# A change to a kernel

A Trainium2 kernel in raw Bass. Each change is traced through the code before it is run; then its result is given, and at the end why.

## The inputs

From the reference program:

~~~python
D_MODEL = 1024
BATCH = 1
SEQ = 512
DEPTH = 2
CHUNK = 64
N_MIXERS = 2
S5_GROUP = 16
S5_GROUPS = D_MODEL // S5_GROUP
S5_STATE = 64
S5_DT_MIN = 0.001
S5_DT_MAX = 0.1
S5_LAMBDA_RE_MAX = -1e-4
DA_HEADS = 8
DA_HEAD_DIM = D_MODEL // DA_HEADS // 2
DA_V_DIM = 2 * DA_HEAD_DIM
ROPE_THETA = 10000.0
Q_BLOCK = 128
MAX_POS_OFFSET = 65536
D_FF = 2816
CONV_WIDTH = 3
EPS = 1e-6
N_S5 = (DEPTH + 1) // 2
N_DA = DEPTH // 2
kernel_name = "hybrid_s5_diffattn_convffn_block"
~~~

The reference program's inputs, by name, type and shape:

~~~text
x: float32 [1, 512, 1024]
c: float32 [1, 1024]
positions: int32 [1, 512]
ada_w: float32 [2, 1024, 6144]
ada_b: float32 [2, 6144]
norm_g: float32 [2, 4, 1024]
s5_a_re: float32 [1, 64, 64]
s5_a_im: float32 [1, 64, 64]
s5_log_dt: float32 [1, 64]
s5_b_re: float32 [1, 64, 64, 16]
s5_b_im: float32 [1, 64, 64, 16]
s5_c_re: float32 [1, 64, 16, 64]
s5_c_im: float32 [1, 64, 16, 64]
s5_d: float32 [1, 1024]
s5_w_glu: float32 [1, 1024, 2048]
da_w_qkv: float32 [1, 1024, 3072]
da_w_o: float32 [1, 1024, 1024]
da_lq1: float32 [1, 64]
da_lk1: float32 [1, 64]
da_lq2: float32 [1, 64]
da_lk2: float32 [1, 64]
da_subln_g: float32 [1, 128]
ffn_w_in: float32 [2, 1024, 5632]
ffn_conv_w: float32 [2, 3, 5632]
ffn_conv_b: float32 [2, 5632]
ffn_w_out: float32 [2, 2816, 1024]
~~~

## The kernel

This version passes the check below. Parts that the changes do not touch are left out, as marked.

~~~python
import math
from contextlib import ExitStack
from functools import partial
import numpy as np
import concourse.bass as bass
from concourse import mybir
F32 = mybir.dt.float32
F32R = mybir.dt.float32r
I32 = mybir.dt.int32
ALU = mybir.AluOpType
ACT = mybir.ActivationFunctionType
AXX = mybir.AxisListType.X
P = 128
D = 1024
SEQ = 512
KT = D // P
UNIT = 2048
DFF = 2816
JT = DFF // P
EPS = 1e-6
CG = 16
GROUPS = D // CG
PAIRS = GROUPS // 2
BL = 8
NB = SEQ // BL
OCTS = 4
PO = PAIRS // OCTS
LAM_MAX = -1e-4
HEADS = 8
HD = 64
QT = SEQ // P
# ... lines 32 to 34 left out
N_GLU, N_FIN, N_FOUT, N_V, N_QK, N_WO = KT, JT, 12, 4, HEADS, 4
U_GLU = 0
U_FIN = (N_GLU, N_GLU + N_FIN + N_FOUT + N_V + N_QK + N_WO)
U_FOUT = (U_FIN[0] + N_FIN, U_FIN[1] + N_FIN)
U_V = U_FOUT[0] + N_FOUT
U_QK = U_V + N_V
U_WO = U_QK + N_QK
N_UNITS = U_FOUT[1] + N_FOUT
N_ADA_PE = 8
# ... lines 44 to 53 left out
def build(nc, a, out_t):
    ctx = ExitStack()
    with ctx:
# ... lines 57 to 66 left out
        def sem(name):
            return ctx.enter_context(nc.semaphore(name))
# ... lines 69 to 71 left out
        whi = at("whi", [P, 2, UNIT], F32R, w_at)
        wlo = at("wlo", [P, 2, UNIT], F32R, w_at + 2 * UNIT * 4)
# ... lines 74 to 76 left out
        hhi = at("hhi", [P, KT, SEQ], F32R, h_at)
        hlo = at("hlo", [P, KT, SEQ], F32R, h_at + KT * SEQ * 4)
# ... lines 79 to 81 left out
        y_late = at("y_late", [P, KT, SEQ], F32, h_at + KT * SEQ * 4)
# ... lines 83 to 134 left out
        ca = sb("ca", [P, 2, SEQ])
        cb = sb("cb", [P, 2, SEQ])
        sq = sb("sq", [P, 2, SEQ])
        ssum = sb("ssum", [P, SEQ])
# ... lines 139 to 145 left out
        modt = sb("modt", [P, 2, 48])
        ada_b = sb("ada_b", [P, 2, 48])
        norm_g = sb("norm_g", [P, 2, 4, KT])
        pre_a = sb("pre_a", [P, 4, KT])
        gate = sb("gate", [P, 4, KT])
# ... lines 151 to 153 left out
        col = sb("col", [P, 8])
# ... lines 155 to 160 left out
        psum = ctx.enter_context(nc.psum_tensor("psum", [P, 8, 512], F32))
        krows = nc.dram_tensor("toeplitz_rows", [D, (2 * BL - 1) * CG], F32).ap()
        raw_landed = [sem("raw_landed0"), sem("raw_landed1")]
        split_hi, split_lo, unit_done = sem("split_hi"), sem("split_lo"), sem("unit_done")
# ... lines 165 to 170 left out
        dve_step, act_step, pool_step = sem("dve_step"), sem("act_step"), sem("pool_step")
# ... lines 172 to 185 left out
        mod_psum, mod_ready = sem("mod_psum"), sem("mod_ready")
        umod_rhs, umod_psum, u_ready = sem("umod_rhs"), sem("umod_psum"), sem("u_ready")
        in_psum, in_read, hx_ready = sem("in_psum"), sem("in_read"), sem("hx_ready")
# ... lines 189 to 198 stand in the diff
        conv_step = sem("conv_step")
        v_copied = sem("v_copied")
        rope_arg, rope_sin, rope_table, lam_exp, lam_arg, lam_ready = (
# ... lines 202 to 216 left out
        def wait(eng, s, n):
            if isinstance(n, int) and n <= 0:
                return
            eng.wait_ge(s, n)
        def pairs(eng, lo, hi, body):
            with eng.Fori(0, (hi - lo) // 2) as i:
                for s in range(2):
# ... lines 224 to 229 stand in the diff
        block = ctx.enter_context(nc.Block())
        @block.sync
        def _(sp):
            sp.dma_start(s5s[:, 0:3, :], a["s5_par"]).then_inc(par_in, 16)
            sp.dma_start(bc_par[:], a["s5_bc"]).then_inc(bc_in, 16)
            sp.dma_start(u[:], a["x_blocks"].rearrange("p (g b) -> p g b", g=GROUPS)).then_inc(u_in, 16)
            def load_ada0(n):
                wait(sp, ada_used, n - 1)
                sp.dma_start(ada0_raw[:, n % 2, :], a["ada_w"][n]).then_inc(ada_landed[n % 2], 16)
            for n in range(N_ADA_PE):
                load_ada0(n)
            sp.wait_ge(k_ready, 1)
            sp.dma_start(krows.rearrange("(t p) k -> p t k", p=P), kpad[:]).then_inc(k_stored, 16)
            sp.wait_ge(k_stored, 16)
            def load_toeplitz(piece):
                wait(sp, y5_psum, piece - 1)
                for s in range(BL):
                    src = krows[2 * PO * CG * piece:2 * PO * CG * (piece + 1), CG * s:CG * s + BL * CG]
                    sp.dma_start(toep[piece % 2][CG * s:CG * (s + 1), :, :],
                                 src.rearrange("(g c) k -> c g k", c=CG)).then_inc(toep_in[piece % 2], 16)
            load_toeplitz(0)
            load_toeplitz(1)
            sp.wait_ge(ada_used, N_ADA_PE)
            for n in range(2):
                sp.dma_start(raw[:, n, :], a["units"][n]).then_inc(raw_landed[n], 16)
            for piece in range(2, OCTS):
                load_toeplitz(piece)
            sp.wait_ge(hx_ready, OCTS)
            sp.dma_start(x[:], a["x_t"].rearrange("(t p) s -> p t s", p=P)).then_inc(x_in, 16)
            def load_unit(n, s, half):
                sp.wait_ge(split_lo, n - 1)
                sp.dma_start(raw[:, s, :], a["units"][n]).then_inc(raw_landed[s], 16)
            def load_ada(m, s):
                wait(sp, ada_added, m - 1)
                sp.dma_start(ada_ring[:, s, :], a["ada_w"][m + N_ADA_PE]).then_inc(ada_landed[s], 16)
            sp.wait_ge(y5_psum, OCTS)
            load_ada(0, 0)
            load_ada(1, 1)
# ... lines 268 to 280 stand in the diff
            pairs(sp, U_V + 2, U_QK + 4, load_unit)
            def swap(h, s, half):
                sp.wait_ge(raw_copied, 2 * h + 2)
                if not isinstance(h, int) or h >= 1:
                    sp.wait_ge(qk_ready, 2 * h)
                for q in range(4):
                    sp.dma_start(qk_sw[32 * (q ^ 1):32 * (q ^ 1) + 32, :, :],
                                 qk_raw[32 * q:32 * q + 32, :, :]).then_inc(swapped, 16)
                load_unit(h + (U_QK + 4), s, None)
            swap(0, 0, None)
            swap(1, 1, None)
# ... lines 292 to 298 stand in the diff
        def _(pool):
            steps = [0]
            def link(ins):
                steps[0] += 1
                ins.then_inc(pool_step, 1)
                pool.wait_ge(pool_step, steps[0])
# ... lines 305 to 308 left out
            nc.gpsimd.memset(col[:, 0:1], 1.0 / D).then_inc(const_ready, 1)
            nc.gpsimd.memset(rot_c[:, :, 0], 1.0).then_inc(rot_init, 1)
            nc.gpsimd.memset(rot_s[:, :, 0], 0.0).then_inc(rot_init, 1)
            for q in range(8):
                pool.wait_ge(usq_ready, q + 1)
                if q == 0:
                    nc.gpsimd.tensor_copy(ssum[:], sq[:, 0, :]).then_inc(usq_added, 1)
                else:
                    pool.wait_ge(usq_added, q)
                    nc.gpsimd.tensor_tensor(ssum[:], ssum[:], sq[:, q % 2, :], ALU.add).then_inc(usq_added, 1)
# ... lines 319 to 324 left out
            for s in range(BL):
# ... lines 326 to 331 left out
                nc.gpsimd.tensor_tensor(lb_re[:, :, s, :], lb_re[:, :, s, :], ta, ALU.subtract).then_inc(lb_ready, 1)
# ... lines 333 to 337 left out
            while m < NB:
                n = min(m, NB - 1 - m)
                t = cb[:, :, :].rearrange("p a s -> p (a s)")[:, 0:PAIRS * n].rearrange("p (g b) -> p g b", b=n)
# ... lines 341 to 344 left out
                if n > 0:
                    link(nc.gpsimd.tensor_tensor(oc, ic, em_c, ALU.mult))
                    link(nc.gpsimd.tensor_tensor(t, is_, em_s, ALU.mult))
                    link(nc.gpsimd.tensor_tensor(oc, oc, t, ALU.subtract))
                    link(nc.gpsimd.tensor_tensor(os, ic, em_s, ALU.mult))
                    link(nc.gpsimd.tensor_tensor(t, is_, em_c, ALU.mult))
                    link(nc.gpsimd.tensor_tensor(os, os, t, ALU.add))
# ... lines 352 to 373 stand in the diff
                pairs(pool, lo, hi, body)
            pool.wait_ge(zt_psum, OCTS)
            for i in range(2):
                nc.gpsimd.memset(ada_acc[:, i, :], 0.0).then_inc(acc_clear, 1)
            add_squares(0)
# ... lines 379 to 392 stand in the diff
            nc.gpsimd.memset(maskw[0:1, 1, :], 1.0).then_inc(mask_ready, 1)
            def rope(h, s):
                for i in range(2):
                    pool.wait_ge(raw_copied, 2 * h + (i + 1))
                    if not isinstance(h, int) or h >= 2:
# ... lines 398 to 406 left out
            def o_low(h, s):
                pool.wait_ge(ot_hi, h + 1)
                nc.gpsimd.tensor_tensor(olo[:, h, :], cb[:, s, :], ohi[:, h, :].bitcast(F32),
                                        ALU.subtract).then_inc(ot_lo, 1)
# ... lines 411 to 414 left out
            def head(h, s, half):
                o_low(h - 4, s)
                rope(h - 1, 1 - s)
            pairs(pool, 4, HEADS, head)
            o_low(HEADS - 4, 0)
            rope(HEADS - 1, 1)
# ... lines 421 to 430 stand in the diff
            for i, (dst, name) in enumerate(((cond[:, 0, :], "c_cols"), (ada_b[:], "ada_b"),
                                             (norm_g[:], "norm_g"), (dskip[:], "d_cols"),
                                             (convp[:], "conv_par"), (sub_g[:], "sub_g"),
# ... lines 434 to 436 left out
            A(s5s[:, 3, :], s5s[:, 2, :], ACT.Tanh, scale=1.0 / 16).then_inc(tanh_ready, 1)
            act.wait_ge(small_in, 16 * 7)
            A(cond[:, 1, :], cond[:, 0, :], ACT.Silu).then_inc(cond_ready, 1)
            act.wait_ge(u_in, 16)
            uf = u[:, :, :].rearrange("p g b -> p (g b)")
            for q in range(8):
                wait(act, usq_added, q - 1)
                A(sq[:, q % 2, :], uf[:, SEQ * q:SEQ * (q + 1)], ACT.Square).then_inc(usq_ready, 1)
            act.wait_ge(tanh_arg, 1)
            A(s5s[:, 8, :], s5s[:, 6, :], ACT.Tanh, scale=0.5).then_inc(tanh_ready, 1)
            act.wait_ge(sine_arg, 1)
            A(s5s[:, 13:17, :], s5s[:, 9:13, :], ACT.Sin).then_inc(sine_ready, 1)
            act.wait_ge(k_psum, 1)
            act.wait_ge(kzero, 1)
            for b in range(2):
                A(kpad[:, 4 * b:4 * b + 4, (BL - 1) * CG:],
                  psum[:, 4 + b, :].rearrange("p (t k) -> p t k", t=4), ACT.Copy).then_inc(k_copied, 1)
            for t in range(16):
                act.wait_ge(inb_psum, t + 1)
                dst = (inb_re if t < 8 else inb_im)[:, 4 * (t % 8):4 * (t % 8) + 4, :]
                A(dst, psum[:, 2 + t % 2, :].rearrange("p (g k) -> p g k", g=4), ACT.Copy).then_inc(inb_ready, 1)
            def split_high(n, s, half):
                act.wait_ge(raw_landed[s], 16 * half + 16)
                if not isinstance(n, int) or n >= 2:
                    act.wait_ge(unit_done, n - 1)
                A(whi[:, s, :], raw[:, s, :], ACT.Copy).then_inc(split_hi, 1)
            def z_steps(piece):
                act.wait_ge(y5_psum, piece + 1)
                wait(act, zt_psum, piece)
                for b in range(2):
                    A(z[:, :, 4 * b:4 * b + 4, :].rearrange("p t g c -> p g t c"),
                      psum[:, 4 + b, :].rearrange("p (g t c) -> p g t c", g=4, t=BL),
                      ACT.Gelu_apprx_tanh).then_inc(z_ready, 1)
            def zt_steps(piece):
                for b in range(2):
                    act.wait_ge(zt_psum, piece + 1)
                    for g2 in range(2):
                        dst = hhi[:, 2 * piece + g2, :].rearrange("p (b t) -> p t b", t=BL)
                        src = psum[:, 2 + b, :].rearrange("p (t g b) -> p g t b", t=4, g=2)
                        ins = A(dst[:, 4 * b:4 * b + 4, :], src[:, g2], ACT.Copy)
                    ins.then_inc(zt_hi, 1)
            for piece in range(OCTS):
                z_steps(piece)
                zt_steps(piece)
# ... lines 481 to 516 stand in the diff
                    act.wait_ge(unit_done, j + (n0 + 1))
                    if not isinstance(j, int) or j >= 2:
                        act.wait_ge(g_lo, j + (g0 - 1))
                    for i, dst in enumerate((ca, cb)):
                        A(dst[:, s, :], psum[:, 2 * s + i, :], ACT.Identity,
                          scale=convp[:, layer, j, i, 2:3], bias=convp[:, layer, j, i, 3:4]).then_inc(tap2, 1)
                    split_high(j + (n0 + 2), s, half + n0 // 2 + 1)
                    act.wait_ge(conv_done, 2 * j + (2 * g0 + 1))
                    A(ca[:, s, :], ca[:, s, :], ACT.Gelu_apprx_tanh).then_inc(gelu_done, 1)
                    act.wait_ge(g_ready, j + (g0 + 1))
                    A(ghi[:, j, :], ca[:, s, :], ACT.Copy).then_inc(g_hi, 1)
                body(0, 0, 0)
# ... lines 529 to 540 stand in the diff
            n = U_V
            split_high(n + 2, 0, (n + 2) // 2)
            act.wait_ge(rope_arg, 1)
            A(sinb[:], sinb[:], ACT.Sin).then_inc(rope_sin, 1)
            A(cosb[:], cosb[:], ACT.Sin).then_inc(rope_sin, 1)
            act.wait_ge(lam_arg, 1)
            A(col[:, 3:5], col[:, 1:3], ACT.Exp).then_inc(lam_exp, 1)
            for m in range(1, N_V):
                split_high(n + m + 2, m % 2, (n + m + 2) // 2)
            def copy_projections(h, s):
                act.wait_ge(unit_done, h + (U_QK + 1))
                if not isinstance(h, int) or h >= 1:
                    act.wait_ge(cos_mul, 2 * h)
                    act.wait_ge(swapped, 64 * h)
                for i in range(2):
                    A(qk_raw[:, i, :], psum[:, 2 * s + i, :], ACT.Copy,
                      scale=HD ** -0.5 if i == 0 else 1.0).then_inc(raw_copied, 1)
            def half_high(h, s, half, part):
                n = h + (U_QK + 1)
                act.wait_ge(raw_landed[1 - s], 16 * (half + (U_QK // 2 + 1) + s))
                act.wait_ge(unit_done, n - 1)
# ... lines 562 to 564 left out
            def out_copy(h, s):
                act.wait_ge(ot_psum, h + 1)
                act.wait_ge(ot_lo, h + 1)
                A(cb[:, s, :], psum[:, 6, :], ACT.Copy, scale=sub_g[:, 0:1]).then_inc(ot_copied, 1)
            def out_high(h, s):
                act.wait_ge(ot_copied, h + 1)
                A(ohi[:, h, :], cb[:, s, :], ACT.Copy).then_inc(ot_hi, 1)
            def exps(h, qt):
# ... lines 573 to 576 left out
                for c in range(2):
                    ins = A(prob[:, pb, c, 0:width], psum[:, 4 + c, 0:width], ACT.Exp,
                            bias=stat[:, 8 * pb + 2 + c:8 * pb + 3 + c],
                            accum_out=stat[:, 8 * pb + 4 + c:8 * pb + 5 + c])
                    ins.then_inc(exp_done, 1)
            def turned(h, qt):
# ... lines 583 to 586 left out
                A(att_t[:, pb, 0:width], psum[:, 6, 0:width], ACT.Copy).then_inc(attt_copied, 1)
            def copy_output(h):
# ... lines 589 to 591 left out
                A(sq[:, 0, :], psum[:, 7, :], ACT.Square).then_inc(osq_done, 1)
                A(o_sb, psum[:, 7, :], ACT.Copy).then_inc(o_copied, 1)
# ... lines 594 to 620 left out
            head(2, 0, 1, first=True, older=False)
            head(3, 1, 1, older=False)
            pairs(act, 4, HEADS, head)
# ... lines 624 to 627 left out
            out_high(HEADS - 2, 0)
            copy_output(HEADS - 1)
            out_copy(HEADS - 1, 1)
# ... lines 631 to 639 stand in the diff
        @block.vector
        def _(dve):
            steps = [0]
            TT, TS, STT = nc.vector.tensor_tensor, nc.vector.tensor_scalar, nc.vector.scalar_tensor_tensor
            def count(ins):
                steps[0] += 1
                return ins.then_inc(dve_step, 1)
            def here():
                dve.wait_ge(dve_step, steps[0])
            def link(ins):
                count(ins)
# ... lines 651 to 766 left out
            nc.vector.tensor_reduce(us, ssum[:].rearrange("p (g b) -> p b g", g=8), AXX, ALU.add).then_inc(usum_ready, 1)
# ... lines 768 to 770 left out
            G = 2 * PO
# ... lines 772 to 800 left out
            dve.wait_ge(ada_used, N_ADA_PE)
# ... lines 802 to 808 left out
            for piece in range(OCTS):
                g = slice(G * piece, G * piece + G)
                for i, op in enumerate((ALU.mult, ALU.add)):
                    c0 = NB + GROUPS * i + G * piece
# ... lines 813 to 824 left out
            def split_low(n, s, half):
                dve.wait_ge(split_hi, n + 1)
                TT(wlo[:, s, :], raw[:, s, :], whi[:, s, :].bitcast(F32), ALU.subtract).then_inc(split_lo, 1)
            def zt_low(piece):
                for b in range(2):
                    dve.wait_ge(zt_hi, 2 * piece + b + 1)
                    for g2 in range(2):
                        src = psum[:, 2 + b, :].rearrange("p (t g b) -> p g t b", t=4, g=2)[:, g2]
                        dst = hlo[:, 2 * piece + g2, :].rearrange("p (b t) -> p t b", t=BL)
                        hi = hhi[:, 2 * piece + g2, :].bitcast(F32).rearrange("p (b t) -> p t b", t=BL)
                        ins = TT(dst[:, 4 * b:4 * b + 4, :], src, hi[:, 4 * b:4 * b + 4, :], ALU.subtract)
                    ins.then_inc(zt_lo, 1)
            for piece in range(OCTS):
# ... lines 838 to 859 left out
                wait(dve, y5_psum, piece - 1)
# ... lines 861 to 864 left out
                count(TT(hr, vr1, rc1, ALU.mult))
                count(TT(ta1, vn1, rs1, ALU.mult))
                count(TT(hn, vn1, rc1, ALU.mult))
                link(TT(tb1, vr1, rs1, ALU.mult))
                link(TT(hr, hr, ta1, ALU.add))
                TT(hn, hn, tb1, ALU.subtract).then_inc(hx_ready, 1)
# ... lines 871 to 874 left out
            for n in range(2):
                split_low(n, n, 0)
            def ada_step(m, e, k, slot):
                dve.wait_ge(ada_landed[e], 16 * k[1])
# ... lines 879 to 896 stand in the diff
                dve.wait_ge(rs_psum, stat_ + 1)
            def post_norm(r):
                spread_rsqrt(2 * r)
# ... lines 900 to 924 stand in the diff
                    for i, dst in enumerate((ca, cb)):
                        dve.wait_ge(tap2, 2 * j + (2 * g0 + i + 1))
                        STT(dst[:, s, 1:], psum[:, 2 * s + i, 0:SEQ - 1], convp[:, layer, j, i, 1:2],
                            dst[:, s, 1:], ALU.mult, ALU.add).then_inc(conv_step, 1)
                    for i, dst in enumerate((ca, cb)):
# ... lines 930 to 943 stand in the diff
                        pairs(dve, 4 * third, 4 * third + 4, partial(body, third=third))
                    pairs(dve, 12, 16, body)
                    dve.wait_ge(mod_psum, 5)
                    modulation(1, range(6))
                    signal(mod_ready)
                    pairs(dve, 16, JT, body)
# ... lines 950 to 966 stand in the diff
                    nc.vector.tensor_copy(v_sb[:, 2 * b:2 * b + 2, 256 * m:256 * m + 256],
                                          psum[:, 2 * (m % 2) + b, :].rearrange("p (t e) -> p t e", t=2)).then_inc(v_copied, 1)
            split_low(U_V + 2, 0, None)
# ... lines 970 to 979 left out
            nc.vector.tensor_reduce(col[:, 1:3], lp, AXX, ALU.add).then_inc(lam_arg, 1)
# ... lines 981 to 995 left out
            def combine(h, qt):
                pb, width = qt % 2, (qt + 1) * P
                st = stat[:, 8 * pb:8 * pb + 8]
                dve.wait_ge(exp_done, 8 * h + (2 * qt + 2))
                nc.vector.reciprocal(st[:, 6:8], st[:, 4:6]).then_inc(att_step, 1)
# ... lines 1001 to 1008 left out
            def head_norm(h):
# ... lines 1010 to 1031 left out
                TT(on[:], o_sb.rearrange("p (t e) -> p t e", t=QT),
                   d.unsqueeze(2).broadcast_to([P, QT, P]), ALU.mult).then_inc(on_ready, 1)
# ... lines 1034 to 1063 left out
            head(2, 0, None, first=True)
            head(3, 1, None)
            pairs(dve, 4, HEADS, head)
            head(HEADS, 0, None)
            head(HEADS + 1, 1, None, split=False)
            for _ in head_norm(HEADS - 1):
                pass
# ... lines 1071 to 1081 stand in the diff
        def _(pe):
            M = nc.tensor.matmul
            def ada_unit(n, s):
                pe.wait_ge(ada_landed[s], 16 * (n // 2) + 16)
                for f in range(2):
                    for k in range(KT):
                        ins = M(psum[:, 7, 2 * n + f:2 * n + f + 1],
# ... lines 1089 to 1091 left out
            def reduce_acc(slot, col0):
                for f in range(THIRD):
                    ins = M(psum[:, 7, col0 + f:col0 + f + 1], ada_acc[:, slot, P * f:P * f + P],
# ... lines 1095 to 1114 left out
            M(psum[:, 6, NB:NB + 2 * GROUPS], sel16[:].rearrange("p t c -> p (t c)"),
              ca[:, 0, 0:2 * GROUPS], start=True, stop=True).then_inc(umod_psum, 1)
            pe.wait_ge(lb_ready, 2 * BL)
            for t in range(16):
                wait(pe, inb_ready, t - 1)
# ... lines 1120 to 1125 left out
            def inputs(piece):
                pe.wait_ge(u_ready, piece + 1)
                wait(pe, in_read, piece)
# ... lines 1129 to 1136 left out
            def outputs(piece):
                pe.wait_ge(toep_in[piece % 2], 16 * BL * (piece // 2 + 1))
                wait(pe, z_ready, 2 * piece)
# ... lines 1140 to 1152 left out
            def back(piece):
                pe.wait_ge(z_ready, 2 * piece + 2)
                wait(pe, zt_lo, 2 * piece)
# ... lines 1156 to 1165 left out
            def gemm_step(s, step, hi, lo, n_cols=None):
                half, k = divmod(step, KT)
                w = slice(P * step, P * step + P)
                out = psum[:, 2 * s + half, :]
                M(out, whi[:, s, w], hi[:, k, :], start=(k == 0), stop=False)
                M(out, whi[:, s, w], lo[:, k, :], start=False, stop=False)
# ... lines 1172 to 1181 stand in the diff
                    pe.wait_ge(y_ready, i - 1)
                gemm(i, s, hhi, hlo)
            pe.wait_ge(zt_lo, 2 * OCTS)
            glu(0, 0, 0)
# ... lines 1186 to 1195 stand in the diff
                M(psum[:, 5, :], ones[:], diag[:].rearrange("p t s -> p (t s)"), start=True,
                  stop=True).then_inc(rs_psum, 1)
            def ffn(layer):
                n0, g0 = U_FIN[layer], layer * JT
                def body(j, s, half):
                    if not isinstance(j, int) or j >= 2:
# ... lines 1202 to 1208 stand in the diff
                    for third in range(3):
                        pairs(pe, max(4 * third + 2, 2), 4 * third + 6, body)
                        pe.wait_ge(ada_added, 2 * N_GLU + 8 * third + 8)
                        reduce_acc(third % 2, THIRD * (3 + third))
                    pairs(pe, 14, JT, body)
                    pe.wait_ge(mod_ready, 1)
                else:
                    pairs(pe, 2, JT, body)
                for hf in range(2):
                    m0 = U_FOUT[layer] + 6 * hf
                    b0 = 4 * (1 - hf)
                    def down(v, s, half, m0=m0, b0=b0):
                        fixed = isinstance(v, int)
                        n_k = min(FOUT_K, JT - FOUT_K * v) if fixed else FOUT_K
                        pe.wait_ge(split_lo, v + (m0 + 1))
                        for k in range(n_k):
                            row = FOUT_K * v + k
                            pe.wait_ge(g_lo, row + (g0 + 1))
                            for f in range(4):
                                w = slice(512 * k + P * f, 512 * k + P * f + P)
                                out = psum[:, b0 + f, :]
                                st = fixed and v == 0 and k == 0
                                sp_ = fixed and row == JT - 1
                                M(out, whi[:, s, w], ghi[:, row, :], start=st, stop=False)
                                M(out, whi[:, s, w], glo[:, row, :], start=False, stop=False)
                                ins = M(out, wlo[:, s, w], ghi[:, row, :], start=False, stop=sp_)
                        ins.then_inc(unit_done, 1)
                    down(0, 0, 0)
                    down(1, 1, 0)
                    pairs(pe, 2, 4, down)
                    down(4, 0, 0)
                    down(5, 1, 0)
            pe.wait_ge(ada_added, 2 * N_GLU)
# ... lines 1242 to 1244 left out
            ffn(0)
            statistic(2)
            statistic(3)
# ... lines 1248 to 1264 stand in the diff
            def scores(h, s, qt):
                if qt == 0:
                    pe.wait_ge(qk_ready, 2 * h + 2)
                if not isinstance(h, int) or 4 * h + qt >= 1:
                    pe.wait_ge(exp_done, 8 * h + 2 * qt)
                width = (qt + 1) * P
                for c in range(2):
                    rows = slice(HD * c, HD * c + HD)
                    M(psum[:, 4 + c, 0:width], qk[rows, s, 0, P * qt:P * qt + P], qk[rows, s, 1, 0:width],
                      start=True, stop=True)
                    ins = M(psum[:, 4 + c, width - HD:width], maskw[0:1, 0, :], maskw[0:1, 1, 0:HD],
                            start=False, stop=True, skip_group_check=True)
# ... lines 1277 to 1297 left out
            def turn_out(h):
                pe.wait_ge(on_ready, h + 1)
                pe.wait_ge(attt_copied, min(4 * h + 7, 4 * HEADS) if isinstance(h, int) else 4 * h + 7)
# ... lines 1301 to 1303 left out
            def project(h, s):
# ... lines 1305 to 1307 left out
                for step in range(2 * KT):
                    ins = gemm_step(s, step, hhi, hlo)
                    if step == 2 * KT - 1:
                        ins.then_inc(unit_done, 1)
# ... lines 1312 to 1318 left out
            def attend(a_, s, fill, first=False):
                for qt in range(QT):
                    scores(a_, s, qt)
                    next(fill, None)
                    last, q = (a_ - 1, 3) if qt == 0 else (a_, qt - 1)
# ... lines 1324 to 1342 left out
            head(2, 0, None, first=True)
            head(3, 1, None)
            pairs(pe, 4, HEADS, head)
# ... lines 1346 to 1349 left out
            turn_out(HEADS - 1)
            for m in range(2):
                wo_step(m, KT - 2)
# ... lines 1353 to 1359 stand in the diff
            ffn(1)
            statistic(6)
def _pair_units(w, rows, left, right, n):
    w = w.reshape(KT, P, -1) if rows is None else rows(w)
    out = np.empty((n, P, 2, KT, P), np.float32)
    for i in range(n):
        for q, c in enumerate((left(i), right(i))):
            out[i, :, q] = w[:, :, c:c + P].transpose(1, 0, 2)
    return out.reshape(n, P, UNIT)
def _units(inp):
    def glu_rows(w):
        return w.reshape(OCTS, PO, 2, CG, -1).transpose(0, 2, 1, 3, 4).reshape(KT, P, -1)
    def down_units(w):
        w = w.reshape(JT, P, D)
# ... lines 1374 to 1385 left out
def _ada_units(w):
    first = w[0].reshape(KT, P, -1)[:, :, :UNIT].reshape(KT, P, N_ADA_PE, 256).transpose(2, 1, 0, 3)
# ... lines 1388 to 1393 left out
def _layout(inp):
# ... lines 1395 to 1399 left out
    half = HD // 2
# ... lines 1401 to 1435 left out
~~~

## The check

Each version is built for the chip and then run in the instruction-level simulator with its race detector on. The run must end, and the outputs must be finite and agree with the reference within bounds. A version can fail by a data race, a semaphore race, a deadlock, NaN or inf, wrong values, a read of memory that it has not written, or a refusal by the build. The simulator fills memory that was never written with NaN and refuses most reads of bytes that still belong to an earlier tile. The race detector takes semaphore waits and drains, with what follows from them, as order. Queue order serves between TensorE's matmuls and transposes, except in the row-tile case below; on another engine it does not order a compute instruction's write after an earlier compute instruction's read, whatever the distance. It also counts as data races, when nothing orders them, two engines on one PSUM bank and 32-partition quadrant, reads included; two matmuls from different row tiles of one tiling mode into one bank and quadrant; and two Pool instructions in which different Q7 cores both read or both write the same 16 partitions, the cores being counted from each operand's start partition. A wait on an engine's compute instruction covers its earlier compute instructions. Most reads of SBUF or PSUM bytes last written under another tensor's name are refused, padding included.

## Change 1, to the kernel above

~~~diff
--- before.py
+++ after.py
@@ -189,10 +189,11 @@
         y5_psum, z_ready, zt_psum, zt_hi, zt_lo = (sem("y5_psum"), sem("z_ready"),
                                                    sem("zt_psum"), sem("zt_hi"), sem("zt_lo"))
         sig_ready, y_ready = sem("sig_ready"), sem("y_ready")
-        sq_ready, sq_added, stat_psum, diag_ready, rs_psum = (
-            sem("sq_ready"), sem("sq_added"), sem("stat_psum"), sem("diag_ready"), sem("rs_psum"))
-        x_ready, t_ready, h_aff, h_hi, h_lo = (sem("x_ready"), sem("t_ready"), sem("h_aff"),
-                                               sem("h_hi"), sem("h_lo"))
+        sq_ready, sq_added, sq_summed, diag_ready, rs_psum = (
+            sem("sq_ready"), sem("sq_added"), sem("sq_summed"), sem("diag_ready"), sem("rs_psum"))
+        x_dve, x_pool, gated, t_ready, h_aff, h_hi, h_lo_dve, h_lo_pool = (
+            sem("x_dve"), sem("x_pool"), sem("gated"), sem("t_ready"), sem("h_aff"), sem("h_hi"),
+            sem("h_lo_dve"), sem("h_lo_pool"))
         tap2, conv_done, gelu_done, g_ready, g_hi, g_lo = (
             sem("tap2"), sem("conv_done"), sem("gelu_done"), sem("g_ready"), sem("g_hi"),
             sem("g_lo"))
@@ -224,6 +225,23 @@
                     body(2 * i + (lo + s), s, i + lo // 2)
         def y_of(r):
             return y_glu if r == 0 else y_late
+        def pooled(stat_):
+            return 0 if stat_ % 2 else 7 if stat_ == 0 else 4
+        def n_added(stat_):
+            return sum(pooled(i) for i in range(stat_))
+        def n_summed(stat_):
+            return KT * stat_ - n_added(stat_)
+        def copied(r):
+            return 0 if r == 0 else KT + 4 * (r - 1)
+        POOL_X = (1, 3, 5)
+        def wait_x(eng, r, f):
+            n = sum(1 for i in POOL_X if i <= f)
+            if f in POOL_X:
+                eng.wait_ge(x_pool, len(POOL_X) * r + n)
+            else:
+                eng.wait_ge(x_dve, (KT - len(POOL_X)) * r + f + 1 - n)
+        def wait_low(eng, r, f):
+            eng.wait_ge(h_lo_pool if f % 2 else h_lo_dve, KT // 2 * r + f // 2 + 1)
         def shift_col(r):
             layer, ffn = (r + 1) // 2, (r + 1) % 2
             return layer, 24 * ffn
@@ -268,13 +286,13 @@
             load_unit(2, 0, None)
             load_unit(3, 1, None)
             def load_both(i, s, half):
+                load_ada(2 * i + 4, 0)
                 load_unit(i + 4, s, half)
-                for e in range(2):
-                    load_ada(2 * i + (2 + e), e)
+                load_ada(2 * i + 5, 1)
+            load_ada(2, 0)
+            load_ada(3, 1)
             pairs(sp, 0, N_GLU + 10, load_both)
-            load_both(N_GLU + 10, 0, None)
-            load_unit(N_GLU + 15, 1, None)
-            pairs(sp, N_GLU + 16, U_V + 2, load_unit)
+            pairs(sp, N_GLU + 14, U_V + 2, load_unit)
             sp.wait_ge(unit_done, U_V)
             sp.dma_start(pos_i[:], a["positions"].partition_broadcast(P)).then_inc(pos_in, 16)
             sp.dma_start(lam_par[:], a["lam_par"].partition_broadcast(P)).then_inc(lam_in, 16)
@@ -292,7 +310,7 @@
             pairs(sp, 2, HEADS, swap)
             pairs(sp, U_WO + 4, N_UNITS, load_unit)
             for f in range(KT):
-                sp.wait_ge(x_ready, 3 * KT + f + 1)
+                wait_x(sp, 3, f)
                 sp.dma_start(out_t[P * f:P * (f + 1), :], x[:, f, :]).then_inc(out_stored, 16)
             sp.wait_ge(out_stored, 16 * KT)
         @block.gpsimd
@@ -352,22 +370,29 @@
                 m *= 2
             nc.gpsimd.memset(col[:, 7:8], 0.0).then_inc(rot_ready, 1)
             def add_squares(stat_):
-                for f in range(KT):
+                for f in range(pooled(stat_)):
                     q = KT * stat_ + f
                     pool.wait_ge(sq_ready, q + 1)
                     if f == 0:
-                        wait(pool, stat_psum, stat_)
+                        wait(pool, sq_summed, n_summed(stat_))
                         nc.gpsimd.tensor_copy(ssum[:], sq[:, q % 2, :]).then_inc(sq_added, 1)
                     else:
-                        pool.wait_ge(sq_added, q)
+                        pool.wait_ge(sq_added, n_added(stat_) + f)
                         nc.gpsimd.tensor_tensor(ssum[:], ssum[:], sq[:, q % 2, :], ALU.add).then_inc(sq_added, 1)
+            def residual(r):
+                for f in POOL_X:
+                    pool.wait_ge(gated, KT * r + f + 1)
+                    nc.gpsimd.tensor_tensor(x[:, f, :], x[:, f, :], y_of(r)[:, f, :], ALU.add).then_inc(x_pool, 1)
             def h_low(k):
-                for f in range(KT):
+                for f in range(1, KT, 2):
                     pool.wait_ge(h_hi, KT * k + f + 1)
-                    nc.gpsimd.tensor_tensor(hlo[:, f, :], cb[:, f % 2, :], hhi[:, f, :].bitcast(F32),
-                                            ALU.subtract).then_inc(h_lo, 1)
+                    nc.gpsimd.tensor_tensor(hlo[:, f, :], cb[:, f // 2 % 2, :], hhi[:, f, :].bitcast(F32),
+                                            ALU.subtract).then_inc(h_lo_pool, 1)
             def ffn_low(layer, lo=0, hi=JT):
                 def body(j, s, half):
+                    pool.wait_ge(gelu_done, j + (layer * JT + 1))
+                    pool.wait_ge(conv_done, 2 * j + (2 * layer * JT + 2))
+                    nc.gpsimd.tensor_tensor(ca[:, s, :], ca[:, s, :], cb[:, s, :], ALU.mult).then_inc(g_ready, 1)
                     pool.wait_ge(g_hi, j + (layer * JT + 1))
                     nc.gpsimd.tensor_tensor(glo[:, j, :], ca[:, s, :], ghi[:, j, :].bitcast(F32),
                                             ALU.subtract).then_inc(g_lo, 1)
@@ -379,14 +404,14 @@
             pool.wait_ge(mod_psum, 2)
             for i in range(2):
                 nc.gpsimd.memset(ada_acc[:, i, :], 0.0).then_inc(acc_clear, 1)
-            add_squares(1)
+            residual(0)
             h_low(0)
             ffn_low(0, 0, 6)
             pool.wait_ge(mod_psum, 3)
             nc.gpsimd.memset(ada_acc[:, 0, :], 0.0).then_inc(acc_clear, 1)
             ffn_low(0, 6, JT)
             add_squares(2)
-            add_squares(3)
+            residual(1)
             h_low(1)
             nc.gpsimd.memset(maskw[0:1, 0, 0:HD], MASKED).then_inc(mask_ready, 1)
             nc.gpsimd.memset(maskw[0:1, 0, HD:P], 0.0).then_inc(mask_ready, 1)
@@ -421,10 +446,11 @@
             for h in range(HEADS - 3, HEADS):
                 o_low(h, h % 2)
             add_squares(4)
-            add_squares(5)
+            residual(2)
             h_low(2)
             ffn_low(1)
             add_squares(6)
+            residual(3)
         @block.scalar
         def _(act):
             A = nc.scalar.activation
@@ -481,36 +507,47 @@
             act.wait_ge(in_psum, OCTS)
             for n in range(2):
                 split_high(n, n, 0)
-            def square(q, src):
-                wait(act, sq_added, q - 1)
+            def square(stat_, f, src):
+                q = KT * stat_ + f
+                if q >= 2:
+                    st, g = divmod(q - 2, KT)
+                    if g < pooled(st):
+                        act.wait_ge(sq_added, n_added(st) + g + 1)
+                    else:
+                        act.wait_ge(sq_summed, n_summed(st) + g + 1 - pooled(st))
                 A(sq[:, q % 2, :], src, ACT.Square).then_inc(sq_ready, 1)
-            def glu(i, s, half):
+            def glu(i, s, half, last=False):
                 act.wait_ge(unit_done, i + 1)
                 if not isinstance(i, int) or i >= 2:
                     act.wait_ge(y_ready, i - 1)
                 A(ca[:, s, :], psum[:, 2 * s + 1, :], ACT.Sigmoid).then_inc(sig_ready, 1)
-                split_high(i + 2, s, half + 1)
+                if not last:
+                    split_high(i + 2, s, half + 1)
                 act.wait_ge(y_ready, i + 1)
                 if not isinstance(i, int) or i >= 2:
                     act.wait_ge(sq_added, i - 1)
                 A(sq[:, s, :], y_glu[:, i, :], ACT.Square).then_inc(sq_ready, 1)
+                if last:
+                    split_high(i + 2, s, half + 1)
             glu(0, 0, 0)
             glu(1, 1, 0)
-            pairs(act, 2, N_GLU, glu)
+            pairs(act, 2, N_GLU - 2, glu)
+            glu(N_GLU - 2, 0, N_GLU // 2 - 1)
+            glu(N_GLU - 1, 1, N_GLU // 2 - 1, last=True)
             def next_input(r):
-                k = r
                 for f in range(KT):
-                    act.wait_ge(x_ready, KT * r + f + 1)
-                    square(KT * (2 * r + 1) + f, x[:, f, :])
+                    wait_x(act, r, f)
+                    square(2 * r + 1, f, x[:, f, :])
                 layer, c0 = shift_col(r)
                 for f in range(KT):
-                    n = KT * k + f
+                    n = KT * r + f
+                    shift = modt[:, layer, c0 + f:c0 + f + 1]
                     act.wait_ge(t_ready, n + 1)
-                    wait(act, h_lo, n - 1)
-                    A(cb[:, f % 2, :], ca[:, f % 2, :], ACT.Identity, scale=pre_a[:, r + 1, f:f + 1],
-                      bias=modt[:, layer, c0 + f:c0 + f + 1]).then_inc(h_aff, 1)
-                    act.wait_ge(h_aff, n + 1)
-                    A(hhi[:, f, :], cb[:, f % 2, :], ACT.Copy).then_inc(h_hi, 1)
+                    if f % 2:
+                        if f >= 5:
+                            act.wait_ge(h_lo_pool, KT // 2 * r + f // 2 - 1)
+                        A(cb[:, f // 2 % 2, :], ca[:, f % 2, :], ACT.Identity, bias=shift)
+                    A(hhi[:, f, :], ca[:, f % 2, :], ACT.Identity, bias=shift).then_inc(h_hi, 1)
             def ffn(layer):
                 n0, g0 = U_FIN[layer], layer * JT
                 def body(j, s, half):
@@ -529,12 +566,18 @@
                 body(1, 1, 0)
                 pairs(act, 2, JT, body)
                 r, m0 = 2 * layer + 1, U_FOUT[layer]
-                for hf in range(2):
-                    last = min(m0 + 6 * hf + 8, N_UNITS)
-                    pairs(act, m0 + 6 * hf + 2, last, split_high)
-                    for f in range(4):
-                        act.wait_ge(y_ready, KT * r + 4 * hf + f + 1)
-                        square(KT * 2 * r + 4 * hf + f, y_late[:, 4 * hf + f, :])
+                pairs(act, m0 + 2, m0 + 8, split_high)
+                for f in range(4):
+                    act.wait_ge(y_ready, copied(r) + f + 1)
+                    square(2 * r, f, y_late[:, f, :])
+                pairs(act, m0 + 8, m0 + 12, split_high)
+                if layer == 0:
+                    split_high(m0 + 12, 0, m0 // 2 + 6)
+                act.wait_ge(unit_done, m0 + 12)
+                for f in range(4, KT):
+                    square(2 * r, f, psum[:, f - 4, :])
+                if layer == 0:
+                    split_high(m0 + 13, 1, m0 // 2 + 6)
             next_input(0)
             ffn(0)
             next_input(1)
@@ -631,9 +674,11 @@
             out_high(HEADS - 1, 1)
             for m in range(N_WO):
                 n = U_WO + m
-                for i in range(2):
-                    act.wait_ge(y_ready, KT * 2 + 2 * m + i + 1)
-                    square(KT * 4 + 2 * m + i, y_late[:, 2 * m + i, :])
+                act.wait_ge(unit_done, n + 1)
+                for f in range(2 * m, 2 * m + 2):
+                    if m < 2:
+                        act.wait_ge(y_ready, copied(2) + f + 1)
+                    square(4, f, y_late[:, f, :] if m < 2 else psum[:, f - 4, :])
                 split_high(n + 2, m % 2, (n + 2) // 2)
             next_input(2)
             ffn(1)
@@ -879,18 +924,25 @@
                 wait(dve, ada_added, m)
                 STT(ada_acc[:, slot, :], ada_ring[:, e, :], cond[:, 1, bass.ds(k[0], 1)],
                     ada_acc[:, slot, :], ALU.mult, ALU.add).then_inc(ada_added, 1)
+            def glu_ada(m, k, e):
+                ada_step(m, e, (k, k + (N_ADA_PE // 2 + 1)), e)
             dve.wait_ge(acc_clear, 2)
-            def glu(i, s, half):
-                for e in range(2):
-                    ada_step(2 * i + e, e, (i, i + (N_ADA_PE // 2 + 1)), e)
+            glu_ada(0, 0, 0)
+            glu_ada(1, 0, 1)
+            def glu(i, s, half, ada=True):
                 dve.wait_ge(sig_ready, i + 1)
                 TT(y_glu[:, i, :], psum[:, 2 * s, :], ca[:, s, :], ALU.mult).then_inc(y_ready, 1)
-                split_low(i + 2, s, half)
-            glu(0, 0, 0)
-            glu(1, 1, 0)
-            pairs(dve, 2, N_GLU, glu)
+                if ada:
+                    glu_ada(2 * i + 2, i + 1, 0)
+                if not isinstance(i, int) or i < N_GLU - 1:
+                    split_low(i + 2, s, half)
+                if ada:
+                    glu_ada(2 * i + 3, i + 1, 1)
+            pairs(dve, 0, N_GLU - 2, glu)
+            glu(N_GLU - 2, 0, None)
+            glu(N_GLU - 1, 1, None, ada=False)
             def spread_rsqrt(stat_):
-                dve.wait_ge(stat_psum, stat_ + 1)
+                dve.wait_ge(sq_summed, n_summed(stat_ + 1))
                 rsqrt(stat[:, 16:16 + QT], psum[:, 4, 0:QT], 1.0, link)
                 TT(diag[:], ident[:].unsqueeze(1).broadcast_to([P, QT, P]),
                    stat[:, 16:16 + QT].unsqueeze(2).broadcast_to([P, QT, P]), ALU.mult).then_inc(diag_ready, 1)
@@ -900,25 +952,37 @@
                 if r == 0:
                     dve.wait_ge(mod_psum, 2)
                     modulation(0, (2, 3, 4, 5))
-                y = y_of(r)
                 if r == 0:
                     dve.wait_ge(x_in, 16)
-                dve.wait_ge(y_ready, KT * (r + 1))
-                dve.wait_ge(sq_ready, KT * (2 * r + 1))
-                count(TT(y[:, 0, :], y[:, 0, :], psum[:, 5, :], ALU.mult))
+                y = y_of(r)
+                def add(f):
+                    if f not in POOL_X:
+                        dve.wait_ge(gated, KT * r + f + 1)
+                        TT(x[:, f, :], x[:, f, :], y[:, f, :], ALU.add).then_inc(x_dve, 1)
                 for f in range(KT):
-                    if f + 1 < KT:
-                        count(TT(y[:, f + 1, :], y[:, f + 1, :], psum[:, 5, :], ALU.mult))
-                    dve.wait_ge(dve_step, steps[0] - (1 if f + 1 < KT else 0))
-                    STT(x[:, f, :], y[:, f, :], gate[:, r, f:f + 1], x[:, f, :], ALU.mult,
-                        ALU.add).then_inc(x_ready, 1)
+                    src = y[:, f, :] if r == 0 or f < 4 else psum[:, f - 4, :]
+                    STT(y[:, f, :], src, gate[:, r, f:f + 1], psum[:, 5, :], ALU.mult,
+                        ALU.mult).then_inc(gated, 1)
+                    if f:
+                        add(f - 1)
+                add(KT - 1)
             def pre_norm(r):
                 spread_rsqrt(2 * r + 1)
+                layer, c0 = shift_col(r)
+                def low(f):
+                    dve.wait_ge(h_hi, KT * r + f + 1)
+                    STT(hlo[:, f, :], ca[:, f % 2, :], modt[:, layer, c0 + f:c0 + f + 1],
+                        hhi[:, f, :].bitcast(F32), ALU.add, ALU.subtract).then_inc(h_lo_dve, 1)
                 for f in range(KT):
-                    n = KT * r + f
-                    wait(dve, h_aff, n - 1)
-                    dve.wait_ge(x_ready, n + 1)
-                    TT(ca[:, f % 2, :], x[:, f, :], psum[:, 5, :], ALU.mult).then_inc(t_ready, 1)
+                    wait_x(dve, r, f)
+                    if f >= 2:
+                        dve.wait_ge(h_hi, KT * r + f - 1)
+                        if f % 2 == 0:
+                            dve.wait_ge(h_lo_dve, KT // 2 * r + f // 2)
+                    STT(ca[:, f % 2, :], x[:, f, :], pre_a[:, r + 1, f:f + 1], psum[:, 5, :], ALU.mult,
+                        ALU.mult).then_inc(t_ready, 1)
+                    if f % 2:
+                        low(f - 1)
             def ffn(layer):
                 n0, g0 = U_FIN[layer], layer * JT
                 def body(j, s, half, third=None):
@@ -930,14 +994,13 @@
                         dve.wait_ge(conv_step, 2 * j + (2 * g0 + i + 1))
                         STT(dst[:, s, 2:], psum[:, 2 * s + i, 0:SEQ - 2], convp[:, layer, j, i, 0:1],
                             dst[:, s, 2:], ALU.mult, ALU.add).then_inc(conv_done, 1)
-                    split_low(j + (n0 + 2), s, half)
-                    dve.wait_ge(gelu_done, j + (g0 + 1))
-                    dve.wait_ge(conv_done, 2 * j + (2 * g0 + 2))
-                    if third is not None:
-                        for e in range(2):
+                    def ada(e):
+                        if third is not None:
                             k = 2 * j + (e - 8 * third)
                             ada_step(2 * j + (2 * N_GLU + e), e, (k, j + (N_ADA_PE // 2 + N_GLU + 1)), third % 2)
-                    TT(ca[:, s, :], ca[:, s, :], cb[:, s, :], ALU.mult).then_inc(g_ready, 1)
+                    ada(0)
+                    split_low(j + (n0 + 2), s, half)
+                    ada(1)
                 if layer == 0:
                     for third in range(3):
                         dve.wait_ge(acc_clear, (4, 4, 5)[third])
@@ -950,17 +1013,20 @@
                 else:
                     pairs(dve, 0, JT, body)
                 r, m0 = 2 * layer + 1, U_FOUT[layer]
-                for hf in range(2):
-                    last = min(m0 + 6 * hf + 8, N_UNITS)
-                    pairs(dve, m0 + 6 * hf + 2, last, split_low)
-                    dve.wait_ge(unit_done, m0 + 6 * (hf + 1))
-                    for f in range(4):
-                        nc.vector.tensor_copy(y_late[:, 4 * hf + f, :], psum[:, 4 * (1 - hf) + f, :]).then_inc(y_ready, 1)
+                pairs(dve, m0 + 2, m0 + 8, split_low)
+                dve.wait_ge(unit_done, m0 + 6)
+                for f in range(4):
+                    nc.vector.tensor_copy(y_late[:, f, :], psum[:, 4 + f, :]).then_inc(y_ready, 1)
+                pairs(dve, m0 + 8, m0 + 12, split_low)
+                if layer == 0:
+                    split_low(m0 + 12, 0, None)
             post_norm(0)
             pre_norm(0)
+            split_low(N_GLU + 1, 1, None)
             ffn(0)
             post_norm(1)
             pre_norm(1)
+            split_low(U_V + 1, 1, None)
             def value_copies(m):
                 dve.wait_ge(unit_done, U_V + m + 1)
                 for b in range(2):
@@ -1071,11 +1137,13 @@
             for m in range(N_WO):
                 n = U_WO + m
                 dve.wait_ge(unit_done, n + 1)
-                for i in range(2):
-                    nc.vector.tensor_copy(y_late[:, 2 * m + i, :], psum[:, 2 * (m % 2) + i, :]).then_inc(y_ready, 1)
-                split_low(n + 2, m % 2, None)
+                for f in range(2 * m, 2 * m + 2 if m < 2 else 0):
+                    nc.vector.tensor_copy(y_late[:, f, :], psum[:, f, :]).then_inc(y_ready, 1)
+                if m < N_WO - 1:
+                    split_low(n + 2, m % 2, None)
             post_norm(2)
             pre_norm(2)
+            split_low(U_FIN[1] + 1, 1, None)
             ffn(1)
             post_norm(3)
         @block.tensor
@@ -1172,10 +1240,14 @@
                 return M(out, wlo[:, s, w], hi[:, k, :], start=False, stop=(k == KT - 1))
             def gemm(n, s, hi, lo, ready=None):
                 pe.wait_ge(split_lo, n + 1)
-                for step in range(2 * KT):
-                    if ready and step < KT:
-                        ready(step)
-                    ins = gemm_step(s, step, hi, lo)
+                if ready:
+                    for k in range(KT):
+                        ready(k)
+                        for half in range(2):
+                            ins = gemm_step(s, KT * half + k, hi, lo)
+                else:
+                    for step in range(2 * KT):
+                        ins = gemm_step(s, step, hi, lo)
                 ins.then_inc(unit_done, 1)
             def glu(i, s, half):
                 if not isinstance(i, int) or i >= 2:
@@ -1186,10 +1258,19 @@
             glu(1, 1, 0)
             pairs(pe, 2, N_GLU, glu)
             def statistic(stat_):
-                pe.wait_ge(sq_added, KT * (stat_ + 1))
-                for t in range(QT):
-                    ins = M(psum[:, 4, t:t + 1], ssum[:, P * t:P * t + P], col[:, 0:1], start=True, stop=True)
-                ins.then_inc(stat_psum, 1)
+                tiles = [ssum[:]] if pooled(stat_) else []
+                if tiles:
+                    pe.wait_ge(sq_added, n_added(stat_ + 1))
+                direct = range(pooled(stat_), KT)
+                for i, (tile_, f) in enumerate([(v, None) for v in tiles]
+                                               + [(sq[:, f % 2, :], f) for f in direct]):
+                    if f is not None:
+                        pe.wait_ge(sq_ready, KT * stat_ + f + 1)
+                    for t in range(QT):
+                        ins = M(psum[:, 4, t:t + 1], tile_[:, P * t:P * t + P], col[:, 0:1],
+                                start=(i == 0), stop=(f == KT - 1), skip_group_check=True)
+                    if f is not None:
+                        ins.then_inc(sq_summed, 1)
                 if stat_ == 0:
                     reduce_acc(1, 2 * THIRD)
                 pe.wait_ge(diag_ready, stat_ + 1)
@@ -1202,7 +1283,7 @@
                         pe.wait_ge(conv_done, 2 * j + (2 * g0 - 2))
                     first = isinstance(j, int) and j == 0
                     gemm(j + n0, s, hhi, hlo,
-                         (lambda k: pe.wait_ge(h_lo, KT * 2 * layer + k + 1)) if first else None)
+                         (lambda k: wait_low(pe, 2 * layer, k)) if first else None)
                 body(0, 0, 0)
                 body(1, 1, 0)
                 if layer == 0:
@@ -1248,17 +1329,20 @@
             for m in range(N_V):
                 s = m % 2
                 pe.wait_ge(split_lo, U_V + m + 1)
+                wait(pe, v_copied, 2 * (m - 1))
+                order = [(t, k) for t in range(QT) for k in range(KT)]
                 if m == 0:
-                    pe.wait_ge(h_lo, 2 * KT)
-                wait(pe, v_copied, 2 * (m - 1))
-                for t in range(QT):
+                    order.sort(key=lambda v: v[1])
+                for t, k in order:
+                    if m == 0 and t == 0:
+                        wait_low(pe, 1, k)
                     out = psum[:, 2 * s + t // 2, 256 * (t % 2):256 * (t % 2) + 256]
                     tok = slice(P * t, P * t + P)
-                    for k in range(KT):
-                        w = slice(256 * k, 256 * k + 256)
-                        M(out, hhi[:, k, tok], whi[:, s, w], start=(k == 0), stop=False)
-                        M(out, hlo[:, k, tok], whi[:, s, w], start=False, stop=False)
-                        ins = M(out, hhi[:, k, tok], wlo[:, s, w], start=False, stop=(k == KT - 1))
+                    w = slice(256 * k, 256 * k + 256)
+                    M(out, hhi[:, k, tok], whi[:, s, w], start=(k == 0), stop=False, skip_group_check=True)
+                    M(out, hlo[:, k, tok], whi[:, s, w], start=False, stop=False, skip_group_check=True)
+                    ins = M(out, hhi[:, k, tok], wlo[:, s, w], start=False, stop=(k == KT - 1),
+                            skip_group_check=True)
                 ins.then_inc(unit_done, 1)
             pe.wait_ge(v_copied, 2 * N_V)
             pe.wait_ge(mask_ready, 3)
@@ -1353,7 +1437,7 @@
             for m in range(2):
                 wo_step(m, KT - 1).then_inc(unit_done, 1)
             for m in range(2, N_WO):
-                pe.wait_ge(y_ready, KT * 2 + 2 * (m - 1))
+                pe.wait_ge(y_ready, copied(2) + 2 * (m - 1))
                 gemm(U_WO + m, m % 2, ohi, olo)
             statistic(4)
             statistic(5)
~~~

### Trace

1. Hunks in order.
- Semaphores: `stat_psum`, `x_ready` and `h_lo` become `sq_summed`, `x_dve`/`x_pool`/`gated` and `h_lo_dve`/`h_lo_pool`.
- Helpers: `pooled`, `n_added`, `n_summed`, `copied`, `wait_x`, `wait_low`.
- Sync: order of `load_ada` and `load_unit`; output waits on `wait_x`.
- Pool: fewer squares into `ssum`, new `residual` on `x`, odd `hlo` tiles, the `ca*cb` product.
- Scalar: `square` waits, late split of unit 9, `hhi` straight from `ca`, squares of tiles 4..7 from PSUM banks 0..3.
- Vector: ada steps moved, `post_norm` with a fused STT into `y`, `pre_norm` with even `hlo`, fewer `y_late` copies, late `split_low`.
- Tensor: `gemm` interleaves halves when `ready`; `statistic` accumulates in bank 4; V unit 0 is ordered by k.

2. Ada and unit streams. Sync now issues ada 2 and 3, then `load_both` for i=0..17, giving ada 4..39 and units 4..21; `pairs` resumes at N_GLU+14=22. All 40 ada pieces and all units are covered once. DVE takes ada 0,1 up front and 2i+2, 2i+3 for i=0..6, so 16 in GLU. For m=2 the wait is 16*(1+5)=96 on slot 0: four PE loads plus m=0 and m=2 make six. This closes.

3. Does deferring `split_low(N_GLU + 1, 1, None)` deadlock? At i=7 Sync wants `load_ada(18)`, needing `ada_added` 17, supplied by m=16 in FFN body 0 before `split_low(10)`. Unit 10 was loaded at i=6, needing `split_lo` 9, which GLU 6 gives. Unit 11 needs `split_lo` 10, given just before `ffn(0)`. PE unit 8 needs only `split_lo` 9. Unit 43 similarly needs `split_lo` 42 for loading; its high split waits `unit_done` 42. No cycle.

4. Square buffers. `pooled` is 7,0,4,0,4,0,4, so `n_added(2)`=7 and `n_summed(2)`=9. Stat 1, f=0: q=8, q-2=6, wait `sq_added` 7. f=1: g=7, wait `sq_summed` 1. Stat 2, f=0: q-2=14, `sq_summed` 1+6+1=8, which is stat 1's f=6. Pool's `ssum` copy for stat 2 waits for 9, after stat 0's reader. The slots are protected.

5. `residual` and `x`. DVE adds tiles 0,2,4,6,7 and Pool 1,3,5; `wait_x` for f=6 gives 5r+4 and for f=7 gives 5r+5, matching. Pool waits `gated`, which follows DVE's `x_in` wait. All cores see equal start partitions. Closed.

6. `pre_norm`. ca[0] at f=2 waits `h_hi` 8r+1 and `h_lo_dve` 4r+1, the Scalar and Vector readers of tile 0. ca[1] at f=3 waits `h_hi` 8r+2. cb slots for odd f are 0,1,0,1; f=5 waits `h_lo_pool` 4r+1 and f=7 waits 4r+2. `low(f - 1)` at f=1 needs `h_hi` 8r+1 only. No cycle or overwrite. `hlo` and `y_late` share bytes, but every x tile precedes the statistic that releases `t_ready`.

7. FFN product on Pool. It waits `gelu_done` j+1 and `conv_done` 2j+2, then Scalar waits `g_ready`; Scalar's refill at j+2 waits `g_lo` for j, later on the same Pool chain. Closed.

8. PSUM bank sharing for deferred squares. Scalar reads banks 0..3 after `unit_done` m0+12; DVE reads them after `rs_psum`, which follows all `sq_ready`. PE's next V write follows statistic 3, needing every x tile and thus every `gated`. W_o units 2 and 3 wait `y_ready` 14 and 16 with `copied(2)`=12. No collision is found. Whether `modulation(0, ...)` ends with a wait before `gate` is read stands in left-out lines.

9. Operands of `post_norm`. For r≥1 and f≥4, src is `psum[:, f - 4, :]`, while the second tensor is `psum[:, 5, :]`. The Trainium skill, in its PSUM page, says a VectorE instruction may take at most one PSUM tensor input, and that a second one is read as zeros without an error. Multiplying by zeros makes `y` tiles 4..7 zero, so half of the residual update is lost in r=1,2,3. Whether the builder objects is not shown by the printed lines.

10. `statistic`, bank 4. The loop is tile outside, t inside, with `start=(i == 0)`. Are the four columns independent? The PSUM page of the Trainium skill says `first_mm` clears the written-bits over the whole 2 KiB bank on the quadrants written, keeping the data; a later matmul without it overwrites where the bit is clear.
Stat 0: i=0 is `ssum`, the sum of seven tiles. t=0 starts and sets column 0; t=1 starts, clears column 0's bit and sets column 1; t=2 and t=3 do likewise. After i=0 only column 3's bit is set. At i=1 (tile 7) column 0 has start False and a clear bit, so it is overwritten with tile 7's sum alone; columns 1 and 2 too. Column 3 adds properly.
So tokens 0..383 get a mean square from one tile of eight, roughly an eighth, and the reciprocal root is about 2.8 times too large. `skip_group_check=True` skips a check; it does not change the bits. The sums stay positive, so the result is finite.

11. Other statistics. Stat 1 has eight direct tiles: the first is lost for columns 0..2, and later passes accumulate, since no more starts follow. Stats 2, 4 and 6 lose `ssum`, half of the tiles. Stat 6 with the last residual reaches the output directly, so a later normalisation cannot hide it.

12. V unit 0. Sorting by k visits t=0,1,2,3 at k=0. t=0 and t=1 share bank 0, columns 0:256 and 256:512; t=1's start clears t=0's bits, so at k=1 the first matmul overwrites t=0's k=0 terms. t=2 loses the same in bank 1. For m≥1 each group finishes before its neighbour starts. The interleaved halves of `gemm` use separate banks 2s and 2s+1, so they are sound.

13. Weighing. The traced waits show neither deadlock nor race. Step 10 is certain on every schedule and met first, at statistic 0; steps 9, 11 and 12 corrupt values further. All are finite. A refusal over step 9's two PSUM inputs is the main alternative, but no printed line establishes it. The forecast is a run to the end with outputs that miss the reference.

Verdict before the run: it gives wrong values (chance of passing: 7 in 100).

### Result

The version was refused by the build.

~~~text
AssertionError: scalar_tensor_tensor: in0 and in1 cannot both be in PSUM; an instruction reads at most one non-scalar input from PSUM (copy one to SBUF first)
  line 1517, in kernel: build(nc, aps, out)
  line 685, in build: @block.vector
  line 1027, in _: post_norm(1)
  line 964, in post_norm: STT(y[:, f, :], src, gate[:, r, f:f + 1], psum[:, 5, :], ALU.mult,
~~~

## Trying a fix

Step 9 found this: line 964's `in0` is bank `f - 4` and `in1` is bank 5, reached from `post_norm(1)`. Copying bank 5 to idle `ssum` supplies the SBUF operand. Steps 10 and 12 hold too, so their start flags are mended.

~~~diff
--- before.py
+++ after.py
@@ -956,4 +956,5 @@
                     dve.wait_ge(x_in, 16)
                 y = y_of(r)
+                link(nc.vector.tensor_copy(ssum[:], psum[:, 5, :]))
                 def add(f):
                     if f not in POOL_X:
@@ -962,5 +963,5 @@
                 for f in range(KT):
                     src = y[:, f, :] if r == 0 or f < 4 else psum[:, f - 4, :]
-                    STT(y[:, f, :], src, gate[:, r, f:f + 1], psum[:, 5, :], ALU.mult,
+                    STT(y[:, f, :], src, gate[:, r, f:f + 1], ssum[:], ALU.mult,
                         ALU.mult).then_inc(gated, 1)
                     if f:
@@ -1269,5 +1270,5 @@
                     for t in range(QT):
                         ins = M(psum[:, 4, t:t + 1], tile_[:, P * t:P * t + P], col[:, 0:1],
-                                start=(i == 0), stop=(f == KT - 1), skip_group_check=True)
+                                start=(i == 0 and t == 0), stop=(f == KT - 1), skip_group_check=True)
                     if f is not None:
                         ins.then_inc(sq_summed, 1)
@@ -1340,5 +1341,6 @@
                     tok = slice(P * t, P * t + P)
                     w = slice(256 * k, 256 * k + 256)
-                    M(out, hhi[:, k, tok], whi[:, s, w], start=(k == 0), stop=False, skip_group_check=True)
+                    M(out, hhi[:, k, tok], whi[:, s, w], start=(k == 0 and t % 2 == 0), stop=False,
+                      skip_group_check=True)
                     M(out, hlo[:, k, tok], whi[:, s, w], start=False, stop=False, skip_group_check=True)
                     ins = M(out, hhi[:, k, tok], wlo[:, s, w], start=False, stop=(k == KT - 1),
~~~

Each fused product now has at most one PSUM tensor. `sq_summed` puts the copy after PE's reads of `ssum`; Pool refills it only after later squares, and `link` waits for the copy. One start per bank clears the bits once, so each other column range is overwritten first and then added to. The risks are a left-out use of `ssum` and a further fault the refusal hid; a pass is likelier than not. Chance of passing: 77 in 100.

The patched version passed the check.

The run confirms that the build accepts the products and that the whole patched version passes the check; it was not run on a chip. The patch cures the fault and keeps the deferred evacuation of tiles 4 to 7. It costs one extra copy in each `post_norm`, `post_norm(0)` included, where `src` is in SBUF already. Neither changed start flag was tested alone. That `ssum` is idle rests partly on left-out lines, as the forecast allowed.

## Why change 1 failed

The deciding rule is that a VectorE instruction takes at most one non-scalar input from PSUM. The build's message states it, and the PSUM page of the Trainium skill gives the same limit.

Before change 1, `nc.vector.tensor_copy` moved all eight tiles of r=1 to 3 into `y_late`, and `y_glu` served r=0, so every product with `psum[:, 5, :]` had its other tensor in SBUF. `post_norm(0)` built because for r=0 the source is always `y`; tiles 0 to 3 of the later calls have that source too.

The start flags come under a second rule, from the same page: a matmul with `first_mm` clears the written-bits of its whole bank on the quadrants it writes. Accumulations interleaved in the same bank and quadrants, on disjoint columns, can therefore have at most one start among them, on the first matmul issued there. Before the change, each column range finished its accumulation before the next one started.

On a chip. The build refuses this version, so no program exists and nothing reaches a chip.

The trace in hindsight. Step 9 reached the exact pair of operands, and its remark "Whether the builder objects is not shown by the printed lines" is true. It went wrong in treating the limit as a matter of values: no tile is multiplied by zeros, because the version is never built. The check lists a refusal by the build among the ways to fail, and the printed `src` and `psum[:, 5, :]` showed a pair that the cited limit does not allow.

Step 13 then leaned on step 10 as "met first, at statistic 0". Execution order was the wrong measure: `post_norm(1)` is built before any instruction runs, so a refusal precedes every wrong value.

Steps 10 and 12 named second faults that the refusal hid. The patched version has neither, but no run shows either of them by itself. Step 11 should have limited the loss of `ssum` in statistics 2, 4 and 6 to columns 0 to 2, since column 3 keeps its bit.

To carry over. When a change lets a VectorE instruction with two tensor inputs read one of them straight from PSUM, evaluate the memory of both inputs for every branch and loop index; a scalar operand does not count. Two in PSUM break the limit. For `scalar_tensor_tensor` the build refuses the kernel, and that ranks ahead of any fault that needs the kernel to run.
